# A change to a kernel

A Trainium2 kernel in raw Bass. Each change is traced through the code before it is run; then its result is given, and at the end why.

## The inputs

From the reference program:

~~~python
D_MODEL = 1024
BATCH = 1
SEQ = 256
DEPTH = 2
CHUNK = 64
MIX_WIDTH = D_MODEL
N_MIXERS = 4
GROUP_WIDTH = MIX_WIDTH // N_MIXERS
POOL_WINDOWS = (2, 4, 8, 16)
POOL_GROUP = GROUP_WIDTH // len(POOL_WINDOWS)
SGU_HEADS = 4
SGU_BLOCK = 128
SGU_HEAD_DIM = GROUP_WIDTH // SGU_HEADS
LRU_BLOCKS = 4
LRU_BLOCK_DIM = GROUP_WIDTH // LRU_BLOCKS
CONV_WIDTH = 4
LRU_C = 8.0
HGRN_HEADS = 4
HGRN_HEAD_DIM = GROUP_WIDTH // HGRN_HEADS
N_IN_SLICES = 9
IN_WIDTH = N_IN_SLICES * GROUP_WIDTH
D_FF = 7 * D_MODEL // 2
N_EXPERTS = 8
TOP_K = 2
N_DENSE = (DEPTH + 1) // 2
N_MOE = DEPTH // 2
EPS = 1e-6
MIN_FORGET = 1e-30
kernel_name = 'hybrid_stream_block'
~~~

The reference program's inputs, by name, type and shape:

~~~text
x: float32 [1, 256, 1024]
c: float32 [1, 1024]
w_mod: float32 [2, 1024, 6144]
b_mod: float32 [2, 6144]
norm_mix: float32 [2, 1024]
norm_ffn: float32 [2, 1024]
norm_final: float32 [1024]
w_in: float32 [2, 1024, 2304]
w_out: float32 [2, 1024, 1024]
pool_w: float32 [2, 4, 64, 64]
pool_scale: float32 [2, 256]
pool_out_norm: float32 [2, 256]
sgu_ws: float32 [2, 4, 128, 128]
sgu_b: float32 [2, 4, 128]
sgu_out_norm: float32 [2, 256]
conv_w: float32 [2, 4, 256]
conv_b: float32 [2, 256]
lru_wa: float32 [2, 4, 64, 64]
lru_ba: float32 [2, 256]
lru_wx: float32 [2, 4, 64, 64]
lru_bx: float32 [2, 256]
lru_lambda: float32 [2, 256]
lru_out_norm: float32 [2, 256]
hgrn_gamma: float32 [2, 256]
hgrn_out_norm: float32 [2, 256]
ffn_w1: float32 [1, 1024, 3584]
ffn_w3: float32 [1, 1024, 3584]
ffn_w2: float32 [1, 3584, 1024]
router_w: float32 [1, 1024, 8]
router_b: float32 [1, 8]
moe_w1: float32 [1, 8, 1024, 3584]
moe_w3: float32 [1, 8, 1024, 3584]
moe_w2: float32 [1, 8, 3584, 1024]
~~~

## The kernel

This version passes the check below. Parts that the changes do not touch are left out, as marked.

~~~python
from contextlib import ExitStack
import concourse.bass as bass
from concourse import mybir
P = 128
D = 1024
KB = D // P
T = 256
TT = T // P
DEPTH = 2
G = 256
CB = G // P
HD = 64
# ... lines 13 to 17 left out
W = 512
NJ = DFF // W
HB = W // P
NE = 8
SLOTS = P
EPS = 1e-6
MIN_FORGET = 1e-30
C = 16
# ... lines 26 to 35 left out
X = mybir.AxisListType.X
# ... lines 37 to 55 left out
HIGHS = 3
assert UNITS % HIGHS == 0
QUARTERS = [u for j in range(NJ + 1) for u in
# ... lines 59 to 68 left out
MOE_ORDER = []
for _J in range(len(GROUPS_OF)):
    MOE_ORDER += _ups(_J)
    if _J:
# ... lines 73 to 79 stand in the diff
    def __init__(self, sem, names):
        self.sem, self.names = sem, names
        self.count = 0
        self.index = {n: i + 1 for i, n in enumerate(names)}
    def at(self, name, rep=0):
        return rep * len(self.names) + self.index[name]
    def said(self, name):
# ... lines 87 to 92 stand in the diff
N_CONSTS = 81
CHAIN = CB * (NC - 1)
STEPS = {
# ... lines 96 to 150 left out
        ("q").split(),
# ... lines 152 to 163 stand in the diff
        ("c").split(),
    "slot_v":
        ("pos none").split(),
# ... lines 167 to 173 left out
        ("s0 s1 spread ah0 ah1 s2 s3 ah2 ah3 s4 s5 ah4 ah5 s6 ah6").split(),
# ... lines 175 to 195 stand in the diff
    with ctx:
        def sb(name, shape, dt=F32):
            return ctx.enter_context(nc.sbuf_tensor(name, shape, dt))
        def sem(name):
            return ctx.enter_context(nc.semaphore(name))
# ... lines 201 to 208 left out
        xn = sb("xn", [P, TT, D])
# ... lines 210 to 212 left out
        gate_row = sb("gate_row", [P, D])
        consts = sb("consts", [P, 7, P])
        ident, ones, head_ones, triu, lower, before, iota_f = (consts[:, i, :] for i in range(7))
# ... lines 216 to 219 left out
        eps_col = sb("eps_col", [P, 1])
        params = sb("params", [P, DEPTH, NROWS])
        c_row = sb("c_row", [KB, P])
        c_act = sb("c_act", [P, KB])
        lru_k = sb("lru_k", [P, DEPTH, 2, CB])
        floor_col = sb("floor_col", [P, DEPTH, 3, CB])
# ... lines 226 to 231 stand in the diff
        shared.enter_context(nc.sbuf_tensor("mod_acc_place", [P, 2, D], F32R))
# ... lines 233 to 235 left out
        h_t = low.enter_context(nc.sbuf_tensor("h_t", [P, KB, T], F32))
# ... lines 237 to 242 left out
        band_b = low.enter_context(nc.sbuf_tensor("band_b", [P, NH, P], F32))
# ... lines 244 to 247 left out
        prow = tmp[0:NROWS, 0, 0:DEPTH * P].rearrange("p (l n) -> p l n", l=DEPTH)
        low.close()
# ... lines 250 to 256 stand in the diff
        dispatch = mb("dispatch", [P, 2, TT, SLOTS])
# ... lines 258 to 264 stand in the diff
        act_low = mb("act_low", [P, 2, W], F32R)
        y_high = mb("y_high", [P, D], F32R)
# ... lines 267 to 274 stand in the diff
        bank = [ctx.enter_context(nc.psum_tensor(f"bank{i}", [P, W], F32)) for i in range(8)]
# ... lines 276 to 279 left out
        s_blk = sem("blocks_loaded")
# ... lines 281 to 286 stand in the diff
        s_const = sem("constants_made")
        s_out = sem("out_stored")
        s_early = sem("first_half_landed")
        def steps(name):
            return Steps(sem(name), STEPS[name])
# ... lines 292 to 298 left out
        res_v = steps("res_v")
# ... lines 300 to 302 left out
        route_v, route_a, route_t = steps("route_v"), steps("route_a"), steps("route_t")
        disp_v, choice_v = steps("disp_v"), steps("choice_v")
        slot_v, slot_a, gather_t = steps("slot_v"), steps("slot_a"), steps("gather_t")
# ... lines 306 to 312 stand in the diff
        def mark(ins, s, name):
            s.said(name)
# ... lines 315 to 329 left out
        def mod_summed(l, n, half=1):
# ... lines 331 to 374 left out
        def moe_low(u, i):
            return ring_low[:, (NPRE + u * NCH + i) % RING, :]
# ... lines 377 to 380 left out
        def unit_at(r, m):
            return r * UNITS + m + 1
        def used_at(r, m):
            return r * UNITS + m + 1
        def quarter(tensor, u):
            kind, j, hb = u
# ... lines 387 to 390 left out
        def quarter_high(m):
            t = tmp_r[:, 6 + 2 * (m % HIGHS):8 + 2 * (m % HIGHS), :].rearrange("p a n -> p (a n)")
            if QUARTERS[m][0] == "w2":
                return t.rearrange("p (o n) -> p o n", o=1)
# ... lines 395 to 402 stand in the diff
            return q == 0 and g * PAIR + u == 0
        def is_last(q, g, u):
            return q == 0 and g * PAIR + u == NE - 1
        block = ctx.enter_context(nc.Block())
        @block.sync
        def _(eng):
# ... lines 409 to 423 left out
            def load_pass(q):
                for c in range(NE * NCH):
# ... lines 426 to 438 left out
                    else:
                        cols = len(GROUPS_OF[j]) * W
                        k = KB * W // cols
# ... lines 442 to 455 stand in the diff
                for k, w in enumerate((a["pool_w"], a["lru_wa"], a["lru_wx"])):
# ... lines 457 to 510 left out
            pos = band_b[:, 0, 0:1]
            made(eng.memset(band_a[:, :, :], 1.0))
            for g, win in enumerate(WINDOWS):
# ... lines 514 to 517 left out
                for m, n in ((band_a[:, g, :], EDGE), (band_b[:, g, :], P)):
                    made(eng.affine_select(out=m, in_=m, compare_op=ALU.is_ge, fill=0.0, base=0,
                                           pattern=[[1, n]], channel_multiplier=-1))
                    made(eng.affine_select(out=m, in_=m, compare_op=ALU.is_ge, fill=0.0, base=win - 1,
# ... lines 522 to 527 stand in the diff
            load_blocks(1)
            eng.wait_ge(mix_v.sem, mix_v.at("yd1", 0))
            load_mask(1)
            eng.wait_ge(res_v.sem, res_v.at("r7", 1))
# ... lines 532 to 542 stand in the diff
            def row_sum_columns(l, part):
                n = MOD_PARTS.index(part)
# ... lines 545 to 580 left out
            def h_made(q, k):
                s, name = {0: (norm_a, "h1"), 2: (norm_v, "h3"), 4: (norm_a, "h5"), 6: (norm_v, "h7")}[k]
                eng.wait_ge(s.sem, s.at(name, q))
# ... lines 584 to 742 left out
            def ffn():
                for m, (kind, j, hb) in enumerate(QUARTERS):
# ... lines 745 to 765 left out
                    else:
# ... lines 767 to 774 left out
                        for tt in range(TT):
                            for half in range(2):
                                o, c, t = bank[4 + 2 * tt + half][:, :], slice(half * W, (half + 1) * W), slice(tt * P, (tt + 1) * P)
                                mm(o, high[:, t], w_h[:, 0, c], start=j == 0 and hb == 0, stop=False)
                                mm(o, high[:, t], w_l[:, 0, c], start=False, stop=False)
                                ins = mm(o, low_[:, t], w_h[:, 0, c], start=False, stop=j == NJ - 1 and hb == HB - 1)
# ... lines 781 to 801 stand in the diff
                for k in range(4):
# ... lines 803 to 821 left out
            def one_expert(q, g, u):
                r = expert(q, g, u)
                old = combined(q, r)
                def three(out_, x_h, x_l, w_h, w_l, first, last):
                    mm(out_, x_h, w_h, start=first, stop=False)
                    mm(out_, x_h, w_l, start=False, stop=False)
                    return mm(out_, x_l, w_h, start=False, stop=last)
# ... lines 829 to 834 left out
                            eng.wait_ge(fill_v.sem, fill_v.at("lb" if half else "la", r))
# ... lines 836 to 854 left out
                def down(j):
                    i = MOE_ORDER.index(("w2", j, 0))
                    eng.wait_ge(moe_v.sem, moe_v.at(f"al{j}", r))
                    w_l = moe_low(u, i).rearrange("p (b n) -> p b n", n=D)
                    for part in range(2):
                        m = 2 * i + part
                        w_h = w_high[:, m % HIGHS, :].rearrange("p (b n) -> p b n", n=D)
                        eng.wait_ge(low_made, unit_at(r, m))
                        for half in range(2):
                            c = slice(half * W, (half + 1) * W)
                            for bb in range(HB // 2):
                                hb = part * HB // 2 + bb
                                h = slice(hb * P, (hb + 1) * P)
                                ins = three(bank[4 + half][:, :], act_high[:, j % 2, h], act_low[:, j % 2, h],
# ... lines 869 to 874 stand in the diff
                else:
# ... lines 876 to 882 stand in the diff
                eng.wait_ge(moe_a.sem, moe_a.at("s1", r))
                up(1, "w1", 0)
                turn(0)
                eng.wait_ge(moe_a.sem, moe_a.at("spread", r))
# ... lines 887 to 893 stand in the diff
# ... lines 894 to 914 left out
                up(3, "w1", 0)
                up(3, "w3", 2)
# ... lines 917 to 932 stand in the diff
# ... lines 933 to 944 left out
                    mark(ins.then_inc(pre_t.sem, 1), pre_t, "rows")
# ... lines 946 to 960 left out
        def _(eng):
# ... lines 962 to 997 left out
                    done(eng, tt_(mod_tmp[:, :], b, bias, ALU.add).then_inc(mod_e.sem, 1), mod_e, "add", rep)
# ... lines 999 to 1005 left out
            def gate(l, which, b):
                rep = 2 * l + which
                eng.wait_ge(s_gate, 16 * (rep + 1))
                eng.wait_ge(gate_t.sem, gate_t.at("sum", rep))
                for half in range(2):
                    g = gate_row[:, half * W:(half + 1) * W]
                    done(eng, tt_(g, b[half][:, :], g, ALU.add).then_inc(gate_v.sem, 1), gate_v, f"g{half}", rep)
# ... lines 1013 to 1019 left out
            def norm_h(q):
                for b in (1, 3):
                    eng.wait_ge(norm_t.sem, norm_t.at(f"t{b}", q))
                    for i in range(2):
                        k = 2 * b + i
                        done(eng, ts_(h_t[:, k, :], bank[4 + b][:, i * T:(i + 1) * T],
# ... lines 1026 to 1032 stand in the diff
                        eng.wait_ge(s.sem, s.at(name, last))
                    c = slice(half * W, (half + 1) * W)
                    done(eng, tt_(t, src[n], gate_row[:, c], ALU.mult).then_inc(res_v.sem, 1),
                         res_v, f"r{2 * n}", rep)
                    done(eng, tt_(x[:, tt, c], x[:, tt, c], t, ALU.add).then_inc(res_v.sem, 1),
                         res_v, f"r{2 * n + 1}", rep)
# ... lines 1039 to 1136 left out
                eng.wait_ge(mix_a.sem, mix_a.at("a1", l))
                v(tt_(t(11), t(10), t(10), ALU.mult).then_inc(mix_v.sem, 1), "a2")
# ... lines 1139 to 1144 left out
                v(tt_(t(9), t(11), t(9), ALU.mult).then_inc(mix_v.sem, 1), "bb")
# ... lines 1146 to 1244 left out
            def at_low(j):
                eng.wait_ge(part_a.sem, part_a.at(f"a{j}"))
                a0 = 2 + 2 * (j % 2)
# ... lines 1248 to 1263 stand in the diff
                    done_(tt_(eq, src, wide_(m), ALU.is_equal).then_inc(route_v.sem, 1), f"eq{n}")
                    done_(stt(out=cand, in0=eq, scalar=-100.0, in1=ids, op0=ALU.mult, op1=ALU.add).then_inc(route_v.sem, 1),
                          f"cand{n}")
                    done_(nc.vector.tensor_reduce(f1, cand, X, ALU.min).then_inc(route_v.sem, 1), f"first{n}")
# ... lines 1268 to 1271 left out
                done_(tt_(sel, sel1, sel2, ALU.add).then_inc(route_v.sem, 1), "sel")
                done_(tt_(d, m2, m1, ALU.subtract).then_inc(route_v.sem, 1), "diff")
                done_(nc.vector.tensor_copy(chosen[:, 1, 0:NE, :].rearrange("p e t -> p t e"), sel).then_inc(route_v.sem, 1),
                      "ch1")
                eng.wait_ge(route_t.sem, route_t.at("pos"))
# ... lines 1277 to 1281 left out
                done_(ts_(r, er, 1.0, None, ALU.add).then_inc(route_v.sem, 1), "one")
                done_(nc.vector.reciprocal(r, r).then_inc(route_v.sem, 1), "w1")
                done_(tt_(er, er, r, ALU.mult).then_inc(route_v.sem, 1), "w2")
                done_(tt_(w, sel1, wide_(r), ALU.mult).then_inc(route_v.sem, 1), "sw1")
                done_(tt_(wt, sel2, wide_(er), ALU.mult).then_inc(route_v.sem, 1), "sw2")
                done_(tt_(wt, wt, w, ALU.add).then_inc(route_v.sem, 1), "wt")
# ... lines 1288 to 1301 stand in the diff
                    done(eng, ts_(dispatch[:, u, tt, :], iota_f, chosen[:, 0, e, tt:tt + 1],
                                  chosen[:, 1, e, tt:tt + 1], ALU.is_equal, ALU.mult).then_inc(disp_v.sem, 1),
                         disp_v, f"d{tt}", rep)
            def dispatch_again(e, u, rep):
# ... lines 1306 to 1308 left out
                for tt in range(TT):
                    done(eng, ts_(dispatch[:, u, tt, :], iota_f, choice[:, u, 0, tt:tt + 1],
                                  choice[:, u, 1, tt:tt + 1], ALU.is_equal, ALU.mult).then_inc(disp_v.sem, 1),
                         disp_v, f"d{tt}", rep)
            def low(r, u, m):
                c = slice(m % 2 * (KB * W // 2), (m % 2 + 1) * (KB * W // 2))
# ... lines 1315 to 1337 stand in the diff
                    old = combined(q, r)
                    first, last = is_first(q, g, u), is_last(q, g, u)
                    old_weight = choice[:, (u + 1) % 2, 2, :] if q else chosen[:, 2, r - 1, :] if r else None
                    def product(j):
                        eng.wait_ge(moe_a.sem, moe_a.at(f"s{j}", r))
                        eng.wait_ge(unit_used, used_at(r, last_unit("w3", j // 2)))
                        done(eng, tt_(act_m[:, j % 2, :], act_s[:, j % 2, :], bank[2 + j % 2][:, :], ALU.mult).then_inc(moe_v.sem, 1),
                             moe_v, f"m{j}", r)
                    def act_lows(j):
                        eng.wait_ge(moe_a.sem, moe_a.at(f"ah{j}", r))
# ... lines 1348 to 1361 stand in the diff
                            if q:
# ... lines 1363 to 1369 left out
                            product(m - 16)
# ... lines 1371 to 1382 stand in the diff
                        if m == 37:
# ... lines 1384 to 1386 left out
            def experts(q):
                if q:
                    done(eng, ts_(chosen[:, 0, 0:NE, :], chosen[:, 0, 0:NE, :], float(-SLOTS), None, ALU.add).then_inc(slot_v.sem, 1),
                         slot_v, "pos")
# ... lines 1391 to 1396 stand in the diff
                    fill_low(part, q * NE, 0)
# ... lines 1398 to 1400 left out
                else:
# ... lines 1402 to 1409 stand in the diff
            mod_part(0, 1)
            eng.wait_ge(pre_t.sem, pre_t.at("rows"))
# ... lines 1412 to 1435 left out
            pv(tt_(e1, e0, e1, ALU.add).then_inc(pre_v.sem, 1), "c1")
# ... lines 1437 to 1447 left out
            for l in range(DEPTH):
# ... lines 1449 to 1460 left out
                if l == 0:
# ... lines 1462 to 1484 stand in the diff
                        eng.wait_ge(res_v.sem, res_v.at(f"r{4 * tt + 3}", after))
                    done(eng, act(unused, x[:, tt, :], ACT.Square, accum_out=norm_s[:, 0, tt:tt + 1]).then_inc(s.sem, 1),
                         s, f"sq{tt}", rep)
                    done(eng, act(norm_s[:, 1, tt:tt + 1], norm_s[:, 0, tt:tt + 1], ACT.Sqrt, bias=eps_col[:, 0:1],
                                  scale=1.0 / D).then_inc(s.sem, 1), s, f"rt{tt}", rep)
            def norm(q):
# ... lines 1491 to 1493 left out
                for b in (0, 2):
                    eng.wait_ge(norm_t.sem, norm_t.at(f"t{b}", q))
                    for i in range(2):
                        k = 2 * b + i
                        done(eng, act(h_t[:, k, :], bank[4 + b][:, i * T:(i + 1) * T], ACT.Identity,
                                      bias=mod_col[:, 2 * q, k:k + 1], scale=mod_col[:, 2 * q + 1, k:k + 1]).then_inc(norm_a.sem, 1),
# ... lines 1500 to 1513 left out
                eng.wait_ge(mix_v.sem, mix_v.at("b1", l))
# ... lines 1515 to 1625 left out
            def at_highs(j):
                eng.wait_ge(ffn_v.sem, ffn_v.at("a1", j))
                if j >= 2:
                    eng.wait_ge(ffn_u.sem, ffn_u.at("q", QUARTER["w2", j - 2, 3]))
# ... lines 1630 to 1646 stand in the diff
                if m % 2 == 0:
                    moe_arrived(eng, q, g, u, m // 2)
                if q or r or m >= HIGHS:
                    eng.wait_ge(unit_used, used_at(r, m - HIGHS))
                c = slice(m % 2 * (KB * W // 2), (m % 2 + 1) * (KB * W // 2))
# ... lines 1652 to 1658 stand in the diff
                    r = expert(q, g, u)
                    old = combined(q, r)
                    first, last = is_first(q, g, u), is_last(q, g, u)
# ... lines 1662 to 1665 left out
                    def gated(j):
# ... lines 1667 to 1669 left out
                        done(eng, act(act_s[:, j % 2, :], bank[j % 2][:, :], ACT.Silu).then_inc(moe_a.sem, 1),
                             moe_a, f"s{j}", r)
                    for m in range(UNITS):
# ... lines 1673 to 1679 stand in the diff
                        if m == 10:
                            eng.wait_ge(moe_t.sem, moe_t.at("spread", r))
                            done(eng, act(spread[:, :], bank[7][:, 0:T], ACT.Copy).then_inc(moe_a.sem, 1),
# ... lines 1683 to 1688 left out
                        if m == 22:
                            act_highs(2)
# ... lines 1691 to 1700 stand in the diff
                        if m == 36:
# ... lines 1702 to 1704 left out
            def experts(q):
                if q:
                    eng.wait_ge(disp_v.sem, disp_v.at("d1", NE))
# ... lines 1708 to 1722 stand in the diff
                     pre_a, "gexp")
                done(eng, act(small[:, 6, 0:DEPTH * CB], small[:, 1, 0:DEPTH * CB], ACT.Exp, scale=-1.0).then_inc(pre_a.sem, 1),
# ... lines 1725 to 1770 left out
            eng.wait_ge(gate_t.sem, gate_t.at("sum", 2 * DEPTH - 1))
            for m in range(HIGHS):
                high(0, 0, 0, m)
# ... lines 1774 to 1783 stand in the diff
        'router_b', 'moe_w1', 'moe_w3', 'moe_w2']
_OUTS = [((1, T, D), 'float32')]
# ... lines 1786 to 1800 left out
~~~

## The check

Each version is built for the chip and then run in the instruction-level simulator with its race detector on. The run must end, and the outputs must be finite and agree with the reference within bounds. A version can fail by a data race, a semaphore race, a deadlock, NaN or inf, wrong values, a read of memory that it has not written, or a refusal by the build. The simulator fills memory that was never written with NaN and refuses most reads of bytes that still belong to an earlier tile.

## Change 1, to the kernel above

~~~diff
--- before.py
+++ after.py
@@ -73,7 +73,7 @@
         MOE_ORDER += [("w2", j, 0) for j in GROUPS_OF[_J - 1]]
 MOE_ORDER += [("w2", j, 0) for j in GROUPS_OF[-1]]
 assert len(MOE_ORDER) == NCH
-COMBINE_BANKS = (6, 7, 4, 5)
+COMBINE = ((0, 0, 6), (1, 0, 4), (0, 1, 7), (1, 1, 5))
 def last_unit(kind, J):
     return max(2 * i + 1 for i, c in enumerate(MOE_ORDER) if c[:2] == (kind, J))
 class Steps:
@@ -87,6 +87,7 @@
         assert self.names[self.count % len(self.names)] == name, (self.names[self.count % len(self.names)], name)
         self.count += 1
 N_ROW_LOADS = 17
+STORES = 3
 FIRST_CONSTS = 10
 DVE_K = 6
 MIX_CONSTS = 22
@@ -152,12 +153,12 @@
     "ffn_u":
         ("q").split(),
     "route_v":
-        ("lg max0 eq0 cand0 first0 pick0 lg2 max1 eq1 cand1 first1 pick1 sel diff ch1 ch0 one w1 w2 sw1 sw2 wt ch2 "
+        ("lgt lg max0 eq0 cand0 first0 pick0 lg2 max1 eq1 cand1 first1 pick1 sel diff ch1 ch0 one w1 w2 sw1 sw2 wt ch2 "
          "most most_i idle").split(),
     "route_a":
         ("exp").split(),
     "route_t":
-        ("logits pos most").split(),
+        ("rows logits pos most").split(),
     "disp_v":
         ("d0 d1").split(),
     "choice_v":
@@ -175,21 +176,23 @@
     "moe_t":
         ("spread t0 t1 t2 t3 t4 t5 t6").split(),
     "comb_v":
-        ("yl0 yl1").split(),
+        ("yg0 yg1 yl0 yl1").split(),
     "comb_a":
         ("yh0 yh1").split(),
     "comb_t":
-        ("c0 c1 c2 c3").split(),
+        ("c00 c10 c01 c11").split(),
     "fill_v":
         ("la lb").split(),
     "fill_a":
         ("x0 x1 x2 x3 h0 x4 x5 x6 x7 h1").split(),
     "sum_v":
-        ("a0 a1 a2 a3").split(),
+        ("a00 a10 a01 a11").split(),
+    "half_t":
+        ("y").split(),
     "end_v":
-        ("rc0 out0 rc1 out1").split(),
+        ("rc0 o00 o01 rc1 o10 o11").split(),
     "end_a":
-        ("sq0 rt0 sq1 rt1").split(),
+        ("table sq00 b0 sq10 b1 sq01 rt0 sq11 rt1").split(),
 }
 def hybrid_stream_block(nc, a, out):
     ctx = ExitStack()
@@ -226,6 +229,8 @@
         small = sb("small", [P, 16, 8])
         sgu_bias = sb("sgu_bias", [NH, P])
         norm_s = sb("norm_s", [P, 4, TT])
+        router = sb("router", [P, KB, NE])
+        router_bias = sb("router_bias", [NE, 1])
         low = ExitStack()
         shared = ExitStack()
         h_low = shared.enter_context(nc.sbuf_tensor("h_low", [P, KB, T], F32R))
@@ -250,7 +255,7 @@
         moe_mem = ExitStack()
         def mb(name, shape, dt=F32):
             return moe_mem.enter_context(nc.sbuf_tensor(name, shape, dt))
-        x_slots = mb("x_slots", [P, 4, SLOTS])
+        x_slots = mb("x_slots", [P, KB, SLOTS])
         x_high = mb("x_high", [P, 2, KB, SLOTS], F32R)
         w_high = mb("w_high", [P, HIGHS, KB * W // 2], F32R)
         x_low = mb("x_low", [P, 2, KB, SLOTS], F32R)
@@ -258,7 +263,7 @@
         choice = mb("choice", [P, 2, 3, TT])
         chosen = mb("chosen", [P, 3, NE + 1, TT])
         spread = mb("spread", [P, T], F32R)
-        moe_sum = mb("moe_sum", [P, TT, D])
+        final_row = mb("final_row", [P, D])
         act_s = mb("act_s", [P, 2, W])
         act_m = mb("act_m", [P, 2, W])
         act_high = mb("act_high", [P, 2, W], F32R)
@@ -267,8 +272,7 @@
         y_low = mb("y_low", [P, D], F32R)
         route = mb("route", [P, 14, TT, NE])
         route_c = mb("route_c", [P, 6, TT, 1])
-        router = mb("router", [P, KB, NE])
-        router_bias = mb("router_bias", [1, NE])
+        logits_t = mb("logits_t", [NE, T])
         most = mb("most", [P, 4])
         most_i = mb("most_i", [P, 1], I32)
         moe_mem.close()
@@ -281,6 +285,7 @@
         s_ws = sem("ws_loaded")
         s_gate = sem("gate_bias_loaded")
         s_router = sem("router_loaded")
+        s_final = sem("final_norm_loaded")
         high_made = sem("high_made")
         low_made = sem("low_made")
         unit_used = sem("unit_used")
@@ -306,7 +311,7 @@
         moe_v, moe_a, moe_t = steps("moe_v"), steps("moe_a"), steps("moe_t")
         comb_v, comb_a, comb_t = steps("comb_v"), steps("comb_a"), steps("comb_t")
         fill_v, fill_a, sum_v = steps("fill_v"), steps("fill_a"), steps("sum_v")
-        end_v, end_a = steps("end_v"), steps("end_a")
+        end_v, end_a, half_t = steps("end_v"), steps("end_a"), steps("half_t")
         def done(eng, ins, s, name, rep=0):
             s.said(name)
             eng.wait_ge(s.sem, s.at(name, rep))
@@ -395,8 +400,12 @@
             return t.rearrange("p (k n) -> p k n", n=P)
         def gated_high(j):
             return tmp_r[:, 12:14, :] if j % 2 else at_high[:, :, :]
+        def out_place(tt):
+            return (act_s if tt == 0 else act_m)[:, :, :].rearrange("p a n -> p (a n)")
         def expert(q, g, u):
             return q * NE + g * PAIR + u
+        def last_sum(rep):
+            return combined(rep, expert(rep, 0, NE))
         def combined(q, r):
             return r - 1 + q
         def is_first(q, g, u):
@@ -442,14 +451,19 @@
                         src = we.rearrange("(k p) n -> p k n", p=P)[:, half * k:(half + 1) * k, j * WIDE:j * WIDE + cols]
                         dst = place.rearrange("p (k n) -> p k n", n=cols)
                     eng.dma_start(dst, src).then_inc(landed[(NPRE + c) % RING], 16)
+            def store(rep):
+                for tt, half in ((0, None), (1, 0), (1, 1)):
+                    c = slice(0, D) if half is None else slice(half * W, (half + 1) * W)
+                    eng.wait_ge(end_v.sem, end_v.at(f"o{tt}{1 if half is None else half}", rep))
+                    eng.dma_start(out[0, tt * P:(tt + 1) * P, c], out_place(tt)[:, c]).then_inc(s_out, 16)
             load_pass(0)
+            store(0)
             eng.wait_ge(route_v.sem, route_v.at("most_i"))
             with eng.If(eng.value_load(most_i[0:1, 0:1], min_val=0, max_val=T) > SLOTS):
                 load_pass(1)
-            for tt in range(TT):
-                eng.wait_ge(end_v.sem, end_v.at(f"out{tt}"))
-                eng.dma_start(out[0, tt * P:(tt + 1) * P, :], xn[:, tt, :]).then_inc(s_out, 16)
-            eng.wait_ge(s_out, 16 * TT)
+                store(1)
+                eng.wait_ge(s_out, 2 * 16 * STORES)
+            eng.wait_ge(s_out, 16 * STORES)
         @block.gpsimd
         def _(eng):
             def load_blocks(l):
@@ -522,6 +536,8 @@
                                            pattern=[[-1, n]], channel_multiplier=1))
                     made(eng.tensor_tensor(m[:, 0:P], m[:, 0:P], ident, ALU.subtract))
             assert consts_made == N_CONSTS
+            eng.dma_start(router[:, :, :], a["router_w"][0].rearrange("(k p) e -> p k e", p=P)).then_inc(s_router, 16)
+            eng.dma_start(router_bias[:, :], a["router_b"].rearrange("o e -> e o")).then_inc(s_router, 16)
             eng.wait_ge(res_v.sem, res_v.at("r7", 0))
             load_gate(0, "g2")
             eng.wait_ge(mix_t.sem, mix_t.at("apool", 0))
@@ -532,11 +548,8 @@
             load_gate(1, "g1")
             eng.wait_ge(res_v.sem, res_v.at("r7", 2))
             load_gate(1, "g2")
-            eng.dma_start(router[:, :, :], a["router_w"][0].rearrange("(k p) e -> p k e", p=P)).then_inc(s_router, 16)
-            eng.dma_start(router_bias[:, :], a["router_b"][0:1, :]).then_inc(s_router, 16)
-            eng.wait_ge(res_v.sem, res_v.at("r7", 2 * DEPTH - 1))
-            eng.dma_start(gate_row[:, :], a["norm_final"].rearrange("(o d) -> o d", o=1).to_broadcast([P, D]))\
-               .then_inc(s_gate, 16)
+            eng.dma_start(final_row[:, :], a["norm_final"].rearrange("(o d) -> o d", o=1).to_broadcast([P, D]))\
+               .then_inc(s_final, 16)
         @block.tensor
         def _(eng):
             mm = nc.tensor.matmul
@@ -781,21 +794,23 @@
                     mark(ins.then_inc(ffn_u.sem, 1), ffn_u, "q")
             def routing():
                 eng.wait_ge(s_router, 32)
+                for k in range(KB):
+                    if k % 2 == 0:
+                        h_made(3, k)
+                    ins = mm(bank[2][0:NE, 0:T], router[:, k, :], h_t[:, k, :], start=k == 0, stop=k == KB - 1)
+                mark(ins.then_inc(route_t.sem, 1), route_t, "rows")
+                eng.wait_ge(route_v.sem, route_v.at("lgt", 0))
                 for tt in range(TT):
-                    for k in range(KB):
-                        if tt == 0 and k % 2 == 0:
-                            h_made(3, k)
-                        mm(bank[2][:, tt * NE:(tt + 1) * NE], h_t[:, k, tt * P:(tt + 1) * P], router[:, k, :],
-                           start=k == 0, stop=False)
-                    ins = mm(bank[2][:, tt * NE:(tt + 1) * NE], ones[0:1, :], router_bias[:, :], start=False, stop=True)
+                    ins = nc.tensor.transpose(bank[3][:, tt * NE:(tt + 1) * NE], logits_t[:, tt * P:(tt + 1) * P],
+                                              ident[0:NE, 0:NE])
                 mark(ins.then_inc(route_t.sem, 1), route_t, "logits")
                 eng.wait_ge(route_v.sem, route_v.at("sel", 0))
                 mm(bank[2][:, 64:64 + NE], before, route[:, 8, 0, :], start=True, stop=True)
                 mm(bank[2][:, 64 + NE:64 + 2 * NE], ones, route[:, 8, 0, :], start=True, stop=False)
                 ins = mm(bank[2][:, 64 + NE:64 + 2 * NE], before, route[:, 8, 1, :], start=False, stop=True)
                 mark(ins.then_inc(route_t.sem, 1), route_t, "pos")
-                mm(bank[3][:, 0:NE], ones, route[:, 8, 0, :], start=True, stop=False)
-                ins = mm(bank[3][:, 0:NE], ones, route[:, 8, 1, :], start=False, stop=True)
+                mm(bank[3][:, 64:64 + NE], ones, route[:, 8, 0, :], start=True, stop=False)
+                ins = mm(bank[3][:, 64:64 + NE], ones, route[:, 8, 1, :], start=False, stop=True)
                 mark(ins.then_inc(route_t.sem, 1), route_t, "most")
                 eng.wait_ge(gate_v.sem, gate_v.at("g1", 2 * DEPTH - 1))
             def gather(b, u, first, name):
@@ -869,6 +884,25 @@
                                             w_h[:, bb, c], w_l[:, hb, c], j == 0 and hb == 0,
                                             j == NJ - 1 and hb == HB - 1)
                         ins.then_inc(unit_used, 1)
+                def last_down(j):
+                    i = MOE_ORDER.index(("w2", j, 0))
+                    eng.wait_ge(moe_v.sem, moe_v.at(f"al{j}", r))
+                    w_l = moe_low(u, i).rearrange("p (b n) -> p b n", n=D)
+                    for half in range(2):
+                        c = slice(half * W, (half + 1) * W)
+                        for part in range(2):
+                            m = 2 * i + part
+                            w_h = w_high[:, m % HIGHS, :].rearrange("p (b n) -> p b n", n=D)
+                            eng.wait_ge(low_made, unit_at(r, m))
+                            for bb in range(HB // 2):
+                                hb = part * HB // 2 + bb
+                                h = slice(hb * P, (hb + 1) * P)
+                                ins = three(bank[4 + half][:, :], act_high[:, j % 2, h], act_low[:, j % 2, h],
+                                            w_h[:, bb, c], w_l[:, hb, c], False, hb == HB - 1)
+                            if half:
+                                ins.then_inc(unit_used, 1)
+                        if half == 0:
+                            mark(ins.then_inc(half_t.sem, 1), half_t, "y")
                 up(0, "w1", 0)
                 if is_first(q, g, u):
                     eng.wait_ge(route_v.sem, route_v.at("most"))
@@ -876,7 +910,7 @@
                     combine(old)
                 up(0, "w3", 2)
                 if not is_first(q, g, u):
-                    eng.wait_ge(sum_v.sem, sum_v.at("a1", old))
+                    eng.wait_ge(sum_v.sem, sum_v.at("a01", old))
                 for tt in range(TT):
                     ins = nc.tensor.transpose(bank[7][:, tt * P:(tt + 1) * P], dispatch[:, u, tt, :], ident)
                 mark(ins.then_inc(moe_t.sem, 1), moe_t, "spread")
@@ -887,7 +921,7 @@
                 turn(1)
                 up(1, "w3", 2)
                 if not is_first(q, g, u):
-                    eng.wait_ge(sum_v.sem, sum_v.at("a3", old))
+                    eng.wait_ge(sum_v.sem, sum_v.at("a11", old))
                 down(0)
                 down(1)
                 turn(2)
@@ -917,16 +951,20 @@
                 down(4)
                 turn(6)
                 down(5)
-                down(6)
+                if is_last(q, g, u):
+                    last_down(6)
+                else:
+                    down(6)
             def combine(rep):
-                eng.wait_ge(comb_a.sem, comb_a.at("yh0", rep))
-                eng.wait_ge(comb_v.sem, comb_v.at("yl1", rep))
-                for n, b in enumerate(COMBINE_BANKS):
-                    tt, half = n // 2, n % 2
+                for tt, half, b in COMBINE:
+                    if tt == 0:
+                        eng.wait_ge(comb_a.sem, comb_a.at(f"yh{half}", rep))
                     mm(bank[b][:, :], spread[:, tt * P:(tt + 1) * P], y_high[:, half * W:(half + 1) * W],
                        start=True, stop=False)
+                    if tt == 0:
+                        eng.wait_ge(comb_v.sem, comb_v.at(f"yl{half}", rep))
                     mark(mm(bank[b][:, :], spread[:, tt * P:(tt + 1) * P], y_low[:, half * W:(half + 1) * W],
-                            start=False, stop=True).then_inc(comb_t.sem, 1), comb_t, f"c{n}")
+                            start=False, stop=True).then_inc(comb_t.sem, 1), comb_t, f"c{tt}{half}")
             eng.wait_ge(s_const, FIRST_CONSTS)
             eng.wait_ge(s_c, 16)
             mark(nc.tensor.transpose(bank[2][:, 0:KB], c_row[:, :], ident[0:KB, 0:KB]).then_inc(pre_t.sem, 1),
@@ -1026,7 +1064,7 @@
                                       mod_col[:, 2 * q + 1, k:k + 1], mod_col[:, 2 * q, k:k + 1], ALU.mult, ALU.add).then_inc(norm_v.sem, 1),
                              norm_v, f"h{k}", q)
             def residual(rep, src, waits):
-                t = h_t[:, 0:2, :].rearrange("p k t -> p (k t)") if rep < 3 else act_s[:, 0, :]
+                t = h_t[:, 0:2, :].rearrange("p k t -> p (k t)")
                 for n in range(4):
                     tt, half = n // 2, n % 2
                     for s, name, last in waits[n]:
@@ -1248,16 +1286,17 @@
                 done(eng, tt_(tmp_r[:, a0:a0 + 2, :], tmp[:, a0:a0 + 2, :], gated_high(j).bitcast(F32),
                               ALU.subtract).then_inc(part_v.sem, 1), part_v, f"a{j}")
             def routing():
-                low(0, 0, 0)
-                gate(1, 1, (bank[0], bank[1]))
                 done_ = lambda ins, name: done(eng, ins, route_v, name)
                 R = route
                 lg, eq, cand, sel1, lg2, sel2, w, pos, sel, wt = (R[:, i, :, :] for i in range(10))
                 m1, f1, m2, d, r, er = (route_c[:, i, :, :] for i in range(6))
                 wide_ = lambda c: c.to_broadcast([P, TT, NE])
                 ids = iota_f[:, 0:NE].unsqueeze(1).to_broadcast([P, TT, NE])
+                eng.wait_ge(route_t.sem, route_t.at("rows"))
+                done_(ts_(logits_t[:, :], bank[2][0:NE, 0:T], router_bias[:, 0:1], None, ALU.add).then_inc(route_v.sem, 1),
+                      "lgt")
                 eng.wait_ge(route_t.sem, route_t.at("logits"))
-                done_(nc.vector.tensor_copy(lg, bank[2][:, 0:TT * NE].rearrange("p (t e) -> p t e", t=TT)).then_inc(route_v.sem, 1),
+                done_(nc.vector.tensor_copy(lg, bank[3][:, 0:TT * NE].rearrange("p (t e) -> p t e", t=TT)).then_inc(route_v.sem, 1),
                       "lg")
                 for n, (src, m, s) in enumerate(((lg, m1, sel1), (lg2, m2, sel2))):
                     done_(nc.vector.tensor_reduce(m, src, X, ALU.max).then_inc(route_v.sem, 1), f"max{n}")
@@ -1288,14 +1327,15 @@
                 done_(nc.vector.tensor_copy(chosen[:, 2, 0:NE, :].rearrange("p e t -> p t e"), wt).then_inc(route_v.sem, 1),
                       "ch2")
                 eng.wait_ge(route_t.sem, route_t.at("most"))
-                done_(nc.vector.tensor_reduce(most[:, 0:1], bank[3][:, 0:NE], X, ALU.max).then_inc(route_v.sem, 1),
+                done_(nc.vector.tensor_reduce(most[:, 0:1], bank[3][:, 64:64 + NE], X, ALU.max).then_inc(route_v.sem, 1),
                       "most")
                 done_(nc.vector.tensor_copy(most_i[:, :], most[:, 0:1]).then_inc(route_v.sem, 1), "most_i")
                 done_(nc.vector.memset(chosen[:, :, NE, :], 0.0).then_inc(route_v.sem, 1), "idle")
+                gate(1, 1, (bank[0], bank[1]))
             def fill_low(part, rep, u):
                 eng.wait_ge(fill_a.sem, fill_a.at(f"h{part}", rep))
                 k = 4 * part
-                done(eng, tt_(x_low[:, u, k:k + 4, :], x_slots[:, :, :], x_high[:, u, k:k + 4, :].bitcast(F32),
+                done(eng, tt_(x_low[:, u, k:k + 4, :], x_slots[:, k:k + 4, :], x_high[:, u, k:k + 4, :].bitcast(F32),
                               ALU.subtract).then_inc(fill_v.sem, 1), fill_v, "lb" if part else "la", rep)
             def dispatch_of(e, u, rep):
                 for tt in range(TT):
@@ -1315,23 +1355,26 @@
                 eng.wait_ge(high_made, unit_at(r, m))
                 tt_(moe_low(u, m // 2)[:, c], moe_slot(u, m // 2)[:, c], w_high[:, m % HIGHS, :].bitcast(F32),
                     ALU.subtract).then_inc(low_made, 1)
+            def y_gates(rep, q, r):
+                for half in range(2):
+                    if half == 0 and isinstance(r, int) and r == NE and q == 0:
+                        eng.wait_ge(half_t.sem, half_t.at("y"))
+                    else:
+                        eng.wait_ge(unit_used, used_at(r, -1))
+                    done(eng, tt_(act_m[:, half, :], bank[4 + half][:, :], gate_row[:, half * W:(half + 1) * W],
+                                  ALU.mult).then_inc(comb_v.sem, 1), comb_v, f"yg{half}", rep)
             def y_lows(rep):
                 for half in range(2):
                     c = slice(half * W, (half + 1) * W)
                     eng.wait_ge(comb_a.sem, comb_a.at(f"yh{half}", rep))
-                    done(eng, tt_(y_low[:, c], bank[4 + half][:, :], y_high[:, c].bitcast(F32),
+                    done(eng, tt_(y_low[:, c], act_m[:, half, :], y_high[:, c].bitcast(F32),
                                   ALU.subtract).then_inc(comb_v.sem, 1), comb_v, f"yl{half}", rep)
-            def sums(rep, weight, which, fresh=False):
-                for n in which:
-                    b = COMBINE_BANKS[n]
-                    eng.wait_ge(comb_t.sem, comb_t.at(f"c{n}", rep))
-                    m = moe_sum[:, n // 2, n % 2 * W:(n % 2 + 1) * W]
-                    if fresh:
-                        ins = ts_(m, bank[b][:, :], weight[:, n // 2:n // 2 + 1], None, ALU.mult)
-                    else:
-                        ins = stt(out=m, in0=bank[b][:, :], scalar=weight[:, n // 2:n // 2 + 1], in1=m,
-                                  op0=ALU.mult, op1=ALU.add)
-                    done(eng, ins.then_inc(sum_v.sem, 1), sum_v, f"a{n}", rep)
+            def sums(rep, weight, which):
+                for tt, half, b in COMBINE[which]:
+                    eng.wait_ge(comb_t.sem, comb_t.at(f"c{tt}{half}", rep))
+                    m = x[:, tt, half * W:(half + 1) * W]
+                    done(eng, stt(out=m, in0=bank[b][:, :], scalar=weight[:, tt:tt + 1], in1=m,
+                                  op0=ALU.mult, op1=ALU.add).then_inc(sum_v.sem, 1), sum_v, f"a{tt}{half}", rep)
             def two_experts(q, g):
                 for u in range(PAIR):
                     r = expert(q, g, u)
@@ -1348,14 +1391,16 @@
                         done(eng, tt_(act_low[:, j % 2, :], bank[6 + j % 2][:, :], act_high[:, j % 2, :].bitcast(F32),
                                       ALU.subtract).then_inc(moe_v.sem, 1), moe_v, f"al{j}", r)
                     for m in range(UNITS):
+                        if m == 2 and not first:
+                            y_gates(old, q, r)
                         if not first or m >= HIGHS:
                             low(r, u, m)
                         if m == 2 and not first:
                             y_lows(old)
                         if m == 6 and not first:
-                            sums(old, old_weight, (0, 1), is_first(q, g, u - 1))
+                            sums(old, old_weight, slice(0, 2))
                         if m == 7 and not first:
-                            sums(old, old_weight, (2, 3), is_first(q, g, u - 1))
+                            sums(old, old_weight, slice(2, 4))
                         if m in (10, 11):
                             product(m - 10)
                         if m == 12:
@@ -1371,12 +1416,10 @@
                         if m == 22:
                             act_lows(2)
                             act_lows(3)
-                        if m == 29 and not last:
-                            fill_low(0, r + 1, (u + 1) % 2)
                         if m in (30, 31):
                             product(m - 26)
-                        if m == 32 and not last:
-                            fill_low(1, r + 1, (u + 1) % 2)
+                        if m in (33, 35) and not last:
+                            fill_low((m - 33) // 2, r + 1, (u + 1) % 2)
                         if m == 34:
                             act_lows(4)
                             act_lows(5)
@@ -1391,6 +1434,7 @@
                     dispatch_again(0, 0, NE)
                     done(eng, nc.vector.memset(choice[:, 1, :, :], 0.0).then_inc(slot_v.sem, 1), slot_v, "none")
                 else:
+                    low(0, 0, 0)
                     low(0, 0, 1)
                     low(0, 0, 2)
                 for part in range(2):
@@ -1402,8 +1446,19 @@
                     with eng.Fori(0, NE // PAIR) as g:
                         two_experts(q, g)
                 end = combined(q, expert(q, 0, NE))
+                y_gates(end, q, expert(q, 0, NE))
                 y_lows(end)
-                sums(end, choice[:, 1, 2, :] if q else chosen[:, 2, NE - 1, :], range(4))
+                sums(end, choice[:, 1, 2, :] if q else chosen[:, 2, NE - 1, :], slice(0, 4))
+            def final(rep):
+                for tt in range(TT):
+                    eng.wait_ge(end_a.sem, end_a.at(f"rt{tt}", rep))
+                    done(eng, nc.vector.reciprocal(norm_s[:, 2, tt:tt + 1], norm_s[:, 1, tt:tt + 1]).then_inc(end_v.sem, 1),
+                         end_v, f"rc{tt}", rep)
+                    for half in range(2):
+                        c = slice(half * W, (half + 1) * W)
+                        done(eng, stt(out=out_place(tt)[:, c], in0=x[:, tt, c], scalar=norm_s[:, 2, tt:tt + 1],
+                                      in1=final_row[:, c], op0=ALU.mult, op1=ALU.mult).then_inc(end_v.sem, 1),
+                             end_v, f"o{tt}{half}", rep)
             eng.wait_ge(pre_a.sem, pre_a.at("c"))
             mod_part(0, 0)
             norm_x(0)
@@ -1462,23 +1517,19 @@
                     ffn()
                     residual(1, [bank[4 + n][:, :] for n in range(4)], [[(ffn_u, "q", len(QUARTERS) - 1)]] * 4)
             routing()
+            eng.wait_ge(s_final, 16)
             experts(0)
+            final(0)
             with eng.If(eng.value_load(most_i[0:1, 0:1], min_val=0, max_val=T) > SLOTS):
+                eng.wait_ge(s_out, 16 * STORES)
                 experts(1)
-            residual(3, [moe_sum[:, n // 2, n % 2 * W:(n % 2 + 1) * W] for n in range(4)], [[]] * 4)
-            eng.wait_ge(s_gate, 16 * (2 * DEPTH + 1))
-            for tt in range(TT):
-                eng.wait_ge(end_a.sem, end_a.at(f"rt{tt}"))
-                done(eng, nc.vector.reciprocal(norm_s[:, 2, tt:tt + 1], norm_s[:, 1, tt:tt + 1]).then_inc(end_v.sem, 1),
-                     end_v, f"rc{tt}")
-                done(eng, stt(out=xn[:, tt, :], in0=x[:, tt, :], scalar=norm_s[:, 2, tt:tt + 1], in1=gate_row[:, :],
-                              op0=ALU.mult, op1=ALU.mult).then_inc(end_v.sem, 1), end_v, f"out{tt}")
+                final(1)
         @block.scalar
         def _(eng):
             act = nc.scalar.activation
             def mean_square(s, rep, after):
                 for tt in range(TT):
-                    unused = xn[:, tt, :] if after == 3 else h_t[:, KB // 2:, :].rearrange("p k t -> p (k t)")
+                    unused = h_t[:, KB // 2:, :].rearrange("p k t -> p (k t)")
                     if after is None:
                         eng.wait_ge(s_x, 16)
                     else:
@@ -1630,17 +1681,18 @@
                 a0 = 2 + 2 * (j % 2)
                 done(eng, act(gated_high(j), tmp[:, a0:a0 + 2, :], ACT.Copy).then_inc(part_a.sem, 1),
                      part_a, f"a{j}")
-            def fill_half(b, part, rep, u):
-                eng.wait_ge(gather_t.sem, gather_t.at(f"g{part}", rep))
-                if part:
-                    eng.wait_ge(fill_v.sem, fill_v.at("la", rep))
-                for k in range(4):
-                    kb = 4 * part + k
-                    done(eng, act(x_slots[:, k, :], b[:, k * P:(k + 1) * P], ACT.Identity,
+            def fill_two(b, first, rep):
+                eng.wait_ge(gather_t.sem, gather_t.at(f"g{first // 4}", rep))
+                if first == 0 and not (isinstance(rep, int) and rep == 0):
+                    eng.wait_ge(fill_v.sem, fill_v.at("lb", rep - 1))
+                for kb in (first, first + 1):
+                    k = kb % 4
+                    done(eng, act(x_slots[:, kb, :], b[:, k * P:(k + 1) * P], ACT.Identity,
                                   bias=mod_col[:, 6, kb:kb + 1], scale=mod_col[:, 7, kb:kb + 1]).then_inc(fill_a.sem, 1),
                          fill_a, f"x{kb}", rep)
-                k = 4 * part
-                done(eng, act(x_high[:, u, k:k + 4, :], x_slots[:, :, :], ACT.Copy).then_inc(fill_a.sem, 1),
+            def fill_high(part, rep, u):
+                k = slice(4 * part, 4 * part + 4)
+                done(eng, act(x_high[:, u, k, :], x_slots[:, k, :], ACT.Copy).then_inc(fill_a.sem, 1),
                      fill_a, f"h{part}", rep)
             def high(q, g, u, m):
                 r = expert(q, g, u)
@@ -1652,7 +1704,8 @@
                 act(w_high[:, m % HIGHS, :], moe_slot(u, m // 2)[:, c], ACT.Copy).then_inc(high_made, 1)
             def y_highs(rep):
                 for half in range(2):
-                    done(eng, act(y_high[:, half * W:(half + 1) * W], bank[4 + half][:, :], ACT.Copy).then_inc(comb_a.sem, 1),
+                    eng.wait_ge(comb_v.sem, comb_v.at(f"yg{half}", rep))
+                    done(eng, act(y_high[:, half * W:(half + 1) * W], act_m[:, half, :], ACT.Copy).then_inc(comb_a.sem, 1),
                          comb_a, f"yh{half}", rep)
             def two_experts(q, g):
                 for u in range(PAIR):
@@ -1673,7 +1726,6 @@
                         if not first or m >= HIGHS:
                             high(q, g, u, m)
                         if m == 2 and not first:
-                            eng.wait_ge(unit_used, used_at(r, -1))
                             y_highs(old)
                         if m in (6, 7):
                             gated(m - 6)
@@ -1691,10 +1743,15 @@
                             act_highs(3)
                         if m in (26, 27):
                             gated(m - 22)
-                        if m == 28 and not last:
-                            fill_half(bank[6], 0, r + 1, (u + 1) % 2)
+                        if m in (28, 29) and not last:
+                            fill_two(bank[6], 2 * (m - 28), r + 1)
+                        if m == 30 and not last:
+                            fill_high(0, r + 1, (u + 1) % 2)
+                            fill_two(bank[7], 4, r + 1)
                         if m == 31 and not last:
-                            fill_half(bank[7], 1, r + 1, (u + 1) % 2)
+                            fill_two(bank[7], 6, r + 1)
+                        if m == 32 and not last:
+                            fill_high(1, r + 1, (u + 1) % 2)
                         if m == 34:
                             act_highs(4)
                             act_highs(5)
@@ -1708,15 +1765,31 @@
                     done(eng, act(spread[:, :], dispatch[:, 0, :, :].rearrange("p t n -> p (t n)"), ACT.Copy).then_inc(slot_a.sem, 1),
                          slot_a, "spread")
                 for part in range(2):
-                    fill_half(bank[4 + part], part, q * NE, 0)
+                    fill_two(bank[4 + part], 4 * part, q * NE)
+                    fill_two(bank[4 + part], 4 * part + 2, q * NE)
+                    fill_high(part, q * NE, 0)
                 if q == 0:
                     for g in range(NE // PAIR):
                         two_experts(q, g)
                 else:
                     with eng.Fori(0, NE // PAIR) as g:
                         two_experts(q, g)
-                eng.wait_ge(unit_used, used_at(expert(q, 0, NE), -1))
                 y_highs(combined(q, expert(q, 0, NE)))
+            def final(rep):
+                unused = x_slots[:, 0:W // SLOTS, :].rearrange("p k n -> p (k n)")
+                done(eng, act(norm_s[:, 1, 0:1], eps_col[:, 0:1], ACT.Sqrt).then_inc(end_a.sem, 1), end_a, "table", rep)
+                for tt in range(TT):
+                    eng.wait_ge(sum_v.sem, sum_v.at(f"a{tt}0", last_sum(rep)))
+                    done(eng, act(unused, x[:, tt, 0:W], ACT.Square, accum_out=norm_s[:, 0, tt:tt + 1]).then_inc(end_a.sem, 1),
+                         end_a, f"sq{tt}0", rep)
+                    done(eng, act(norm_s[:, 3, tt:tt + 1], norm_s[:, 0, tt:tt + 1], ACT.Identity, bias=eps_col[:, 0:1],
+                                  scale=1.0 / D).then_inc(end_a.sem, 1), end_a, f"b{tt}", rep)
+                for tt in range(TT):
+                    eng.wait_ge(sum_v.sem, sum_v.at(f"a{tt}1", last_sum(rep)))
+                    done(eng, act(unused, x[:, tt, W:D], ACT.Square, accum_out=norm_s[:, 0, tt:tt + 1]).then_inc(end_a.sem, 1),
+                         end_a, f"sq{tt}1", rep)
+                    done(eng, act(norm_s[:, 1, tt:tt + 1], norm_s[:, 0, tt:tt + 1], ACT.Sqrt, bias=norm_s[:, 3, tt:tt + 1],
+                                  scale=1.0 / D).then_inc(end_a.sem, 1), end_a, f"rt{tt}", rep)
             def layer_constants():
                 eng.wait_ge(pre_v.sem, pre_v.at("gd1"))
                 done(eng, act(small[:, 5, 0:2 * CB], small[:, 4, 0:2 * CB], ACT.Exp).then_inc(pre_a.sem, 1),
@@ -1774,10 +1847,12 @@
             eng.wait_ge(route_v.sem, route_v.at("diff"))
             done(eng, act(route_c[:, 5, :, :], route_c[:, 3, :, :], ACT.Exp).then_inc(route_a.sem, 1), route_a, "exp")
             experts(0)
+            final(0)
             eng.wait_ge(route_v.sem, route_v.at("most_i"))
             with eng.If(eng.value_load(most_i[0:1, 0:1], min_val=0, max_val=T) > SLOTS):
+                eng.wait_ge(s_out, 16 * STORES)
                 experts(1)
-            mean_square(end_a, 0, 3)
+                final(1)
 _INS = ['x', 'c', 'w_mod', 'b_mod', 'norm_mix', 'norm_ffn', 'norm_final', 'w_in', 'w_out', 'pool_w', 'pool_scale',
         'pool_out_norm', 'sgu_ws', 'sgu_b', 'sgu_out_norm', 'conv_w', 'conv_b', 'lru_wa', 'lru_ba', 'lru_wx', 'lru_bx',
         'lru_lambda', 'lru_out_norm', 'hgrn_gamma', 'hgrn_out_norm', 'ffn_w1', 'ffn_w3', 'ffn_w2', 'router_w',
~~~

### Trace

1. Hunks in order.
- `COMBINE_BANKS` becomes `COMBINE`: banks 6, 4, 7, 5 in the order c00 c10 c01 c11.
- `STORES = 3`. Step lists change: `lgt`, `rows`, `yg0 yg1`, `a00 a10 a01 a11`, `half_t`, `end_v`, `end_a`.
- `router` and `router_bias` become permanent, and the bias is [NE, 1].
- `x_slots` grows to KB blocks. `moe_sum` goes, `final_row` and `logits_t` come. New semaphore `s_final`.
- Sync: three output stores per pass from `act_s` and `act_m`, the second pass inside the If.
- GpSimd: router loads move earlier, and `final_row` loads after `load_gate(1, "g2")`.
- Tensor: router product is transposed (bank 2 rows, bank 3 transpose). `most` moves to columns 64:72. `last_down` and a reordered `combine` are added.
- Vector: `gate(1, 1)` and `low(0, 0, 0)` move. `y_gates` is new, `sums` adds into `x`, `fill_low` runs at m 33 and 35, `final` is new.
- Scalar: `fill_two`, `fill_high`, `y_highs` from `act_m`, and `final`.

2. Space. Per partition, `x_slots` adds 2048 bytes, `final_row` replaces 8192 by 4096, and `logits_t` adds 1024. The router's 256 bytes and its bias leave the MoE area. That area shrinks by more than 1 KiB, and the permanent area grows by about 300 bytes. No growth worth summing.

3. Does the shift of `w_high` by 2048 bytes, or the early `final_row` load, hit live bytes? `x_slots` plus `x_high` now end at 12288, and `w_high` covers 12288 to 36864. `h_t` is 8192 bytes. `high(0, 0, 0, m)` is issued after `gate_t.at("sum", 2 * DEPTH - 1)`, possibly while the router product reads `h_t`. The `final_row` DMA follows `res_v.at("r7", 2)`, when the mixer of layer 1 has been consumed; the earlier router DMA into this area had the same wait. The allocations between `mod_acc_place` and `h_t`, and after it, are left out. No printed line shows an overlap, but this stays a residual risk.

4. Routing. Eight matmuls with stationary `router[:, k, :]` [128, 8] and moving `h_t[:, k, :]` [128, 256] give [8, 256] in bank 2. Vector waits for `rows` (1) and adds `router_bias[:, 0:1]`, a pointer scalar on 8 partitions. Who orders that scalar's DMA for Vector? Tensor waits `s_router` for 32 before `rows`, and Vector waits `rows`, so the chain covers it. The transpose of [8, 128] with an 8x8 identity gives [128, 8] at bank 3 columns 0:8 and 8:16, and `lg` reads 0:16 after `logits`.

5. Bank 3 is written again by `most` at 64:72. Could that meet Vector's `lg` read? Tensor waits `route_v.at("sel", 0)` first, and `sel` follows `lg`. The `start=True` clears bits and not data, and the old columns are already read. Bank 2 columns 64 onward are likewise written after `lgt`. `up(0, "w3", 2)` uses banks 2 and 3 only after `most`.

6. `gate(1, 1)` now comes after `idle`. Tensor waits `gate_v.at("g1", 2 * DEPTH - 1)` at the end of its routing, before the experts reuse banks 0 and 1. Vector's route steps need Tensor's `rows`, `logits`, `pos` and `most`, all issued before that wait. No cycle. `low(0, 0, 0)` moves into `experts(0)`, so each of units 0, 1, 2 is still done once.

7. Fill, first trip: `fill_two(bank[4], 0, 0)`, `(bank[4], 2, 0)`, `fill_high(0)`, then the bank 5 half. The names emitted are x0 x1 x2 x3 h0 x4 x5 x6 x7 h1, as in `fill_a`. Inside an expert: m 28 gives x0 x1, m 29 gives x2 x3, m 30 gives h0 x4 x5, m 31 gives x6 x7, m 32 gives h1. The same order.

8. Does overwriting `x_slots` race with Vector's subtraction? Fill rep 1 waits `fill_v.at("lb", 0)`, done at the head of `experts(0)`. Rep 4 waits lb of 3, which Vector does at m 35 of expert 2, while Scalar is at m 28 of expert 3. At q = 1 rep 8 waits lb of 7. All reachable. Vector's m 33 needs h0 (Scalar m 30) and m 35 needs h1 (Scalar m 32). The tensor-side waits around gather and `turn(5)` are left out; if one were on `lb`, its later place could matter, which the printed lines do not show.

9. `y_gates` for r = 1 at m 2: `used_at(1, -1)` = UNITS, the count when expert 0 has used all its units. It reads banks 4 and 5 and writes `act_m`. Is `act_m` still being transposed? The last `down(6)` came after `turn(6)` and after `al6`, so its readers are finished. Scalar copies from `act_m` after `yg`, and Vector subtracts after `yh`. `product(0)` at m 10 follows `yl1`, hence follows both Scalar reads.

10. Progress around m 2: Scalar finishes `high(2)` and waits yg0. Vector issues `y_gates` before `low(2)` and needs only the former expert's units. Then `y_lows` waits for `yh`. Tensor can finish units 0 to 3, then `combine(old)`. Vector at m 6 waits c00 and c10, and at m 7 c01 and c11. Tensor's next wait, `a01`, follows `up(0, "w3", 2)`, which already needs unit 7 low, issued by Vector before those sums. Closed.

11. Banks in `combine`: c10 writes bank 4 after yh0, which implies yg0 has read it. c01 waits yh1, so bank 5 is free before c11. Spread's transpose into bank 7 waits a01, `turn(0)` into bank 6 follows a00, and `down(0)` waits a11, the last of four. Tensor may write bank 4 while Vector reads bank 5: different banks, which the PSUM page of the Trainium skill allows.

12. `last_down(6)` at expert 7. Chunk 20 gives units 40 and 41, in high slots 1 and 2 of three. Half 0 waits both lows without releasing either. `high(41)` needs unit 38, released by `down(5)`. Half 0 ends with `half_t` = 1, half 1 releases twice, so the total is still 8 * UNITS. Vector reads bank 4 while Tensor writes bank 5. `start` is False for j = 6 and `stop` falls on hb = HB - 1.

13. Arithmetic: gate * y, dispatched and weighted, added to `x`, equals the old x + gate * sum. For q = 1 the first combine, old = 8, reads finite bank contents with weight `choice[:, 1]` set to zero, so `x` is unchanged. `last_sum(0)` = 7, and `last_sum(1)` = 16 - 1 + 1 = 16, the end value in Vector.

14. `final(0)`: Scalar writes `unused` over `x_slots[:, 0:4]`. Does Vector still read it? Scalar waits a00 of rep 7, later in Vector than its waited `lb` of rep 7. Names run table sq00 b0 sq10 b1 sq01 rt0 sq11 rt1, as listed. The sum is eps + s0/D, then + s1/D under the root, as before. Vector waits `s_final` at 16 before `experts(0)`.

15. Stores. Sync waits o01, o10, o11. Three DMAs give `s_out` = 48, and only the full count is awaited, which is the DMA page's condition. Scalar and Vector wait for 48 before pass 1 rewrites `act_s` and `act_m`. `store(1)` follows `end_v` rep 1, hence follows the first stores; the taken branch waits 96. Vector's writes to `act_m` follow `yh1` through `y_lows`.

16. Weighing. The riskiest new access is `y_gates` writing `act_m` and reading bank 4 during the last expert; `half_t.at("y")` closes it, since turns and `al6` precede it. No printed line yields a fault. What remains is the unseen layout and the unseen tensor waits. The forecast is a pass.

Verdict before the run: it passes the check (chance of passing: 77 in 100).

### Result

The version passed the check.

## Why change 1 passed

A near version failed with a semaphore race:

~~~text
SemaphoreRace: DVE (I-12421) waits for semaphore $111 gate_bias_loaded >= 64, which can be met by Pool (I-1057) (incremented it to 64) and also by Pool (I-1058) (incremented it to 80): on hardware the wait may pass after either.
~~~

From that version to this one:

~~~diff
--- before.py
+++ after.py
@@ -286,4 +286,5 @@
         s_gate = sem("gate_bias_loaded")
         s_router = sem("router_loaded")
+        s_final = sem("final_norm_loaded")
         high_made = sem("high_made")
         low_made = sem("low_made")
@@ -549,5 +550,5 @@
             load_gate(1, "g2")
             eng.dma_start(final_row[:, :], a["norm_final"].rearrange("(o d) -> o d", o=1).to_broadcast([P, D]))\
-               .then_inc(s_gate, 16)
+               .then_inc(s_final, 16)
         @block.tensor
         def _(eng):
@@ -1517,5 +1518,5 @@
                     residual(1, [bank[4 + n][:, :] for n in range(4)], [[(ffn_u, "q", len(QUARTERS) - 1)]] * 4)
             routing()
-            eng.wait_ge(s_gate, 16 * (2 * DEPTH + 1))
+            eng.wait_ge(s_final, 16)
             experts(0)
             final(0)
~~~

The change drops the wait on `res_v.at("r7", 2 * DEPTH - 1)` before the `norm_final` DMA. That DMA now follows `load_gate(1, "g2")` directly. Vector's `gate(1, 1)` has rep = 2*1 + 1 = 3 and waits `s_gate` for 16 * 4 = 64.

In the near version the final load also incremented `s_gate`, to 80. The message names that pair: Pool I-1057 to 64 and I-1058 to 80, either able to meet DVE's wait for 64. The two DMAs are likely those of `load_gate(1, "g2")`, whose body is left out, and `final_row`.

In the old kernel the removed `r7` wait protected the count, since that residual comes after `gate(1, 1)`.

Here `.then_inc(s_final, 16)` gives the final load its own semaphore, and Vector waits `s_final` for 16 before `experts(0)`. Only gate loads then remain on `s_gate`, and their printed waits on `r7` separate successive loads.

The rule is in the message and in the Trainium skill's DMA page: two DMAs in flight that share a semaphore can fill each other's count. On a chip, `gate_row` could be read before it has fully landed; not run.

The trace in hindsight. The forecast was right. Step 14, "Vector waits `s_final` at 16", met the deciding line but not its reason. Step 3 took up the early `final_row` load only as an overlap of bytes, and step 6 never tested the count of 64 on `s_gate`.

Step 10 is false where it says of unit 7's low "issued by Vector before those sums". At m = 6 the sums a00 and a10 precede `low(r, u, 7)`; only a01 and a11 follow it. No cycle arises, because `combine(old)` precedes `up(0, "w3", 2)`.

Steps 3 and 8 left doubts on left-out lines: the layout and the tensor-side fill waits. The pass settles them for the simulator only.

To carry over. When a change removes the wait in front of a DMA, check whether an earlier DMA on the same semaphore can still be in flight while another engine waits for the lower count. If so, give the later DMA its own semaphore and its own wait, or a wait that holds it back until the earlier DMA has landed or, as in the old kernel, until the lower count has been used, or let the other engine wait for the full count of both, as Tensor does on `s_router` for 32.
